# A change to a kernel

A Trainium2 kernel in raw Bass. Each change is traced through the code before it is run; then its result is given, and at the end why.

## The inputs

From the reference program:

~~~python
D_MODEL = 1024
BATCH = 1
SEQ = 512
DEPTH = 2
N_MIXERS = 2
N_CONV = (DEPTH + 1) // 2
N_ATTN = DEPTH // 2
CONV_WIDTH = 31
N_HEADS = 8
HEAD_DIM = D_MODEL // (2 * N_HEADS)
V_DIM = 2 * HEAD_DIM
Q_BLOCK = 128
NUM_BUCKETS = 32
MAX_EXACT = NUM_BUCKETS // 2
MAX_DISTANCE = 128
D_FF = int(math.ceil(8 * D_MODEL / 3 / 256) * 256)
PLE_DIM = 256
EPS = 1e-6
CHUNK = 64
A_HEADS = 8
A_HEAD_DIM = 64
A_WIDTH = A_HEADS * A_HEAD_DIM
IDX_HEADS = 8
IDX_DIM = 64
TOPK_MAX = 256
B_WIDTH = 512
B_GROUPS = 8
SHORT_CONV = 3
C_WIDTH = 512
POOL_WINDOWS = (2, 4, 8, 16)
C_GROUPS = len(POOL_WINDOWS)
C_GROUP_DIM = C_WIDTH // C_GROUPS
D_HEADS = 8
D_NOPE = 64
D_ROPE = 32
D_V = 64
Q_LORA = 384
KV_LORA = 256
ROPE_BASE = 10000.0
D_FF_2 = 2816
FFN_CONV = 3
LN_EPS = 1e-5
RMS_EPS = 1e-6
DN_ALPHA = (2 * DEPTH) ** 0.25
DN_BETA = (8 * DEPTH) ** -0.25
NEG = -1e30
EVEN_IN = sum(EVEN_SIZES)
EVEN_OUT = A_WIDTH + B_WIDTH
ODD_SIZES = (C_WIDTH, Q_LORA, KV_LORA, D_ROPE)
N_ODD = DEPTH // 2
def setup_inputs(seed=0):
    out = dict(first_inputs(seed))
    for name, value in second_inputs(seed + 1).items():
        if name != "x":
            out[name + "_2"] = value
    return out
def setup_inputs(seed=0):
    import zlib
    import numpy as np
    out = dict(_drawn_inputs(seed))
    spreads = {}
    factors = {'attn_lambda_k2': 2.992,
     'ple_norm_g': 3.713,
     'ada_b_2': 3.18,
     'ln_mix_g_2': 3.728,
     'ln_mix_b_2': 3.979,
     'ln_ffn_g_2': 3.982,
     'ln_ffn_b_2': 4.013,
     'q_norm_g_2': 8.0,
     'w_uq_2': 4.317,
     'kv_norm_g_2': 8.0}
    for name, (base, spread) in spreads.items():
        noise = np.random.default_rng([zlib.crc32(name.encode()), seed]).standard_normal(out[name].shape)
        drawn = base * np.exp(spread * noise) if base else spread * noise
        out[name] = __import__('jax').numpy.asarray(drawn.astype(out[name].dtype))
    for name, factor in factors.items():
        out[name] = (out[name] * factor).astype(out[name].dtype)
    return out
~~~

## The kernel

This version passes the check below. Parts that the changes do not touch are left out, as marked.

~~~python
import math
from contextlib import ExitStack
import concourse.bass as bass
import numpy as np
from concourse import mybir
F32 = mybir.dt.float32
F32R = mybir.dt.float32r
ALU = mybir.AluOpType
ACT = mybir.ActivationFunctionType
AX = mybir.AxisListType
P = 128
S = 512
# ... lines 13 to 15 left out
FF = 2816
FC = FF // P
HC = FC // 2
# ... lines 19 to 22 left out
HEADS = 8
# ... lines 24 to 27 left out
NEG = -1e30
# ... lines 29 to 50 left out
CONST_WIDTHS = [("ident", P), ("flip", P), ("ones", P), ("ones64", P), ("key_fold", P), ("chunkmask", P),
                ("ahead", P), ("first_counts", 64), ("fold", 32), ("eps", 2), ("zero", 1)]
# ... lines 53 to 66 left out
def plan_slots():
    stages, loads, tiles_after, split_no, width = {}, [], [], [], []
    tiles = splits = 0
    def stage(name, slots, tiles_of_slot, transfers=1):
        nonlocal tiles, splits
        stages[name] = (len(loads), slots, tiles)
        for j in range(slots):
# ... lines 74 to 79 left out
            width.append(HC * P if down else WIDTHS.get(name, SLOT))
    def ffn(n):
        for part in "ab":
            stage(f"up{n}{part}", HC, 2, 2)
# ... lines 84 to 140 left out
    def next(self, sem, n=1):
# ... lines 142 to 147 left out
        self.engine, self.sem = engine, sem
# ... lines 149 to 151 left out
        self.base += self.local
        self.local, self.per = 0, per
    def step(self, st):
        assert self.local in (0, self.per), self.local
        self.local = 0
        self.step_base = st.at(lambda j: j * self.per)
    def end(self, n):
        assert self.local == self.per, self.local
        self.base += n * self.per
        self.local = self.step_base = 0
    def __call__(self, instruction, open_=0):
        instruction.then_inc(self.sem, 1)
        self.local += 1
        self.engine.wait_ge(self.sem, self.base + self.step_base + self.local - open_)
def build(nc, a, out):
    stages, landed_due, tiles_after, split_no, slot_width, hi_free = plan_slots()
    n_slots = len(slot_width)
    with ExitStack() as ctx:
        place = [-(-nc.sbuf_base // 32) * 32]
        def region(floats, *tensors):
            made = [nc.alloc_sbuf_tensor_at(name, [P, n_], dt, offset=place[0] + 4 * at) for name, at, n_, dt in tensors]
            place[0] += -(-4 * floats // 32) * 32
            return made if len(made) > 1 else made[0]
        def sb(name, width, dt=F32):
            return region(width, (name, 0, width, dt))
        def sem(name):
            return ctx.enter_context(nc.semaphore(name))
        pairs = [region(SLOT, (f"weight_raw{s}", 0, SLOT, F32), (f"weight_lo{s}", 0, SLOT, F32R)) for s in range(RING)]
        raw, w_lo = [r for r, _ in pairs], [l for _, l in pairs]
# ... lines 181 to 189 stand in the diff
        p_sb, p_lo, p_hi = region(4 * S, ("p_sb", 0, 4 * S, F32), ("p_lo", 0, 2 * S, F32R), ("p_hi", 2 * S, 2 * S, F32R))
        mod = sb("mod", 96)
        small = sb("small", 64)
        ada_rows = sb("ada_rows", 6 * D // TURN)
        norm_gain, norm_shift = sb("norm_gain", 3 * DC), sb("norm_shift", 3 * DC)
        ps = ctx.enter_context(nc.psum_tensor("ps", [P, 8, S], F32))
        bias_rows = nc.dram_tensor("bias_rows", [HEADS, 640], F32).ap()
        def chunk(t, c, n=1):
            return t[:, c * S:(c + n) * S]
        third_wo = stages["wo"][0] + 2
        def w_hi(k):
            return act_hi[:, 0:SLOT] if k == third_wo else hi_ring[k % HI_RING]
        def pcol(name, i=0):
            at = PARAM_AT[name] + i
            return par[:, at:at + 1]
        def pcol_at(name, st, f):
            if st.counter is None:
                return pcol(name, f(st.first))
            return par[:, bass.ds(st.at(lambda j: PARAM_AT[name] + f(j)), 1)]
        def chunk_at(t, st, f):
            if st.counter is None:
                return chunk(t, f(st.first))
            return t[:, bass.ds(st.at(lambda j: f(j) * S), S)]
        def const(name, width=None):
# ... lines 214 to 220 stand in the diff
        rinv = [chunk(tmp, 4), chunk(tmp, 5)]
        act_tmp = [chunk(tmp, 6), chunk(tmp, 7)]
        ada_acc = arena[:, 0:D]
        ada_turned = arena[:, D:2 * D]
        ada_slot = [arena[:, (6 + s) * D:(7 + s) * D] for s in range(2)]
        conv_out = arena[:, 0:DC * S]
        WP = sum((b + 1) * P for b in range(NB))
        p_off = [sum((x + 1) * P for x in range(b)) for b in range(NB)]
# ... lines 229 to 235 stand in the diff
            "dsa": [arena[:, 5120:5120 + WP], arena[:, 5120 + WP:5120 + 2 * WP]],
            "mla": [arena[:, 5632:5632 + WP], arena[:, 5632 + WP:5632 + 2 * WP]],
        }
        def cut(t, at, n_):
            return t[:, at:at + n_]
        pt_even = [cut(p_sb, 0, 512), cut(p_sb, 512, 384), cut(p_sb, 896, 256), cut(p_sb, 1152, 128)]
        pt_rest = [cut(p_sb, 1280, 384), cut(p_sb, 1664, 256), cut(p_sb, 1920, 128)]
        TURNED = {
            "diff": [pt_even, [cut(act, 21 * S, 512), cut(arena, 7680, 384), cut(tmp, 2 * S, 256), cut(arena, 8064, 128)]],
            "dsa": [pt_even, [cut(arena, 7680, 512)] + pt_rest],
            "mla": [pt_even, [cut(arena, 3072, 512)] + pt_rest],
        }
        def probs(kind, g, comp, b):
            at = comp * WP + p_off[b]
            return MAPS[kind][g % 2][:, at:at + (b + 1) * P]
        def probs_t(kind, g, kc):
            return TURNED[kind][g % 2][kc]
        PADW = CONV - 1 + S
        conv_in = [act[:, i * PADW:(i + 1) * PADW] for i in range(3)]
        side_at = 3 * PADW
        side_acc = [act[:, side_at + i * S:side_at + (i + 1) * S] for i in range(2)]
        side_prod = [act[:, side_at + i * S:side_at + (i + 1) * S] for i in range(2, 5)]
        diag_at = side_at + 5 * S
        early_taps, late_taps = sum(PE_TAPS[:5]), sum(PE_TAPS[5:])
        diag_early, diag_late = arena[:, DC * S:DC * S + early_taps * P], act[:, diag_at:diag_at + late_taps * P]
        pe_base = [sum(PE_TAPS[:c]) for c in range(DC)]
        side_base = [sum(SIDE_TAPS[:c]) for c in range(DC)]
        side_adds = [sum(SIDE_TAPS[:c]) - c for c in range(DC + 1)]
        def tap_diag(c, t):
            at = pe_base[c] + t
            src, at = (diag_early, at) if c < 5 else (diag_late, at - early_taps)
            return src[:, at * P:(at + 1) * P]
        def tap_columns(c0, c1):
            at = PARAM_AT["conv_dw_w"]
            return [par[:, at + c * CONV:at + c * CONV + PE_TAPS[c]] for c in range(c0, c1)]
        E_Q, E_K, E_QI, E_KI, E_CV, E_SC = 0, 4, 8, 12, 13, 17
        e_pad = act[:, 20 * S:20 * S + 2 + S]
        def even_q(g):
            return chunk(act, (E_QI if g % 2 else E_Q) + g // 2)
        def even_k(g):
            return [rinv[0], rinv[1], sum1, sum2][g // 2] if g % 2 else chunk(act, E_K + g // 2)
        def distance_rows(g):
            return slice(0, 64) if g % 2 else slice(64, P)
        square_sum_bank = ps[:, 5]
        full_bank = [ps[:, 5], ps[:, 7]]
        index_w = small[:, 0:32]
        index_raw = rinv[0]
        POOLW = 16 + S
        pool_in = [act[:, 16 * S + g * POOLW:16 * S + (g + 1) * POOLW] for g in range(4)]
        lat = [arena[:, 3072 + i * S:3072 + (i + 1) * S] for i in range(5)]
        key_parts = act[:, 16 * S + 4 * POOLW:17 * S + 4 * POOLW]
        nmax = small[:, 32:40]
        rowsum = small[:, 40:48]
        rowinv = small[:, 48:56]
        lam = small[:, 56:64]
        cond = small[:, 0:8]
        qkv_root, value_root = sum2, small[:, 8:12]
        landed = [sem(f"weights_landed{s}") for s in range(RING)]
        ada_landed = [sem(f"ada_landed{s}") for s in range(2)]
        inputs_landed = sem("inputs_landed")
        x_landed = [sem(f"x_landed{c}") for c in range(DC)]
# ... lines 297 to 303 stand in the diff
        tile_used = sem("tile_used")
        h_ready = sem("h_ready")
        squared = sem("squared")
        summed = sem("summed")
        stat_done = sem("stat_done")
        half_chain = sem("half_chain")
        x_free = sem("x_free")
        mean_done = sem("mean_done")
        sums_ready = sem("sums_ready")
        var_stat = sem("var_stat")
        h_new = sem("h_new")
        mean_copied = sem("mean_copied")
        centred = sem("centred")
        gains_ready = sem("gains_ready")
        odd_ready, index_ready = sem("odd_ready"), sem("index_ready")
        even_copied, rows_landed = sem("even_copied"), sem("rows_landed")
        index_copied, index_turned = sem("index_copied"), sem("index_turned")
        lat_ready = sem("lat_ready")
        key_turned = sem("key_turned")
        key_folded = sem("key_folded")
        key_copied = sem("key_copied")
        var_done = sem("var_done")
        rinv_done = sem("rinv_done")
        t_ready = sem("t_ready")
        hi_done = sem("hi_done")
        x_ready = sem("x_ready")
        w_rounded = sem("w_rounded")
        w_ready = sem("w_ready")
        p_rounded, p_ready = sem("p_rounded"), sem("p_ready")
# ... lines 333 to 387 left out
        def _(sp):
            n = Tally()
            for c in range(DC):
                sp.dma_start(chunk(h, c), a["x_t"][c * P:(c + 1) * P]).then_inc(x_landed[c], 16)
                if c == 3:
                    sp.dma_start(con[:], a["consts"]).then_inc(con_landed, 16)
            sp.dma_start(par[:], a["params"]).then_inc(par_landed, 16)
            def load(name, sources, unroll=4, only=None):
                k0, slots, _ = stages[name]
                def body(st):
                    s = (k0 + st.first) % RING
                    if k0 + st.first >= RING:
                        sp.wait_ge(tile_done, st.at(lambda j: tiles_after[k0 + j - RING]))
                    for dst, src in sources(st, raw[s]):
                        sp.dma_start(dst, src).then_inc(landed[s], 16)
# ... lines 403 to 405 left out
                run_steps(sp, slots, body, unroll, peel=4)
# ... lines 407 to 422 left out
            def ffn(i, gate, up, dn, at_b=0):
                for z, part in enumerate("ab"):
                    first = z * HC * P
                    load(f"up{i}{part}", pair(gate, up, first, at_b + first))
                    load(f"down{i}{part}", plain(dn[first:first + HC * P], 0, HC, P))
            for j in range(DC):
                load("pw1", pair(a["conv_w_pw1"], a["conv_w_pw1"], 0, D), only=j)
                if j == 0:
                    sp.dma_start(v_sb[0:BUCKETS, 0:HEADS], a["rel_bias"]).then_inc(inputs_landed, 16)
                    sp.dma_start(v_sb[0:BUCKETS + 1, 8:648], a["bucket_of"]).then_inc(inputs_landed, 16)
            sp.wait_ge(bias_sb, 1)
            sp.dma_start(bias_rows, act[0:HEADS, 20 * S:20 * S + 640]).then_inc(bias_stored, 16)
            load("pw2", plain(a["conv_w_pw2"]))
            sp.dma_start(p_sb[:, 0:2 * S].rearrange("p (c n) -> p c n", c=2), a["p_t"][0].rearrange("(c p) n -> p c n", p=P)).then_inc(p_landed, 16)
# ... lines 437 to 443 left out
            def load_bias(hd):
                if hd >= 2:
                    sp.wait_ge(max_done, 2 * NB * (hd - 1))
                sp.dma_start(bias_tab[hd % 2], bass.AP(bias_rows.tensor, hd * 640, [[1, P], [1, S]])).then_inc(bias_landed[hd % 2], 16)
            for u in range(4):
                load_unit(u)
            sp.wait_ge(bias_stored, 16)
            sp.wait_ge(mod_ready, n.next(mod_ready))
            load_bias(0)
            load_bias(1)
            for hd, units in ((2, (4, 5)), (3, (6, 7)), (4, (8,)), (5, (9, 10)), (6, (11,))):
                for u in units:
                    load_unit(u)
                load_bias(hd)
            load("wo", plain(a["attn_w_o"]), only=0)
            load("wo", plain(a["attn_w_o"]), only=1)
            load_bias(7)
            load("wo", plain(a["attn_w_o"]), only=2)
            load("wo", plain(a["attn_w_o"]), only=3)
            sp.wait_ge(tile_done, stages["wo"][2] + 1)
            sp.dma_start(p_sb[:, 0:2 * S].rearrange("p (c n) -> p c n", c=2), a["p_t"][1].rearrange("(c p) n -> p c n", p=P)).then_inc(p_landed, 16)
            ffn(1, a["ffn_w_gate"][1], a["ffn_w_up"][1], a["ffn_w_down"][1])
            load("ple1", pair(a["ple_w_gate"][1], a["ple_w_proj"][1], kb=2))
            def load_rows(heads):
                for g in heads:
                    r = distance_rows(g)
                    sp.dma_start(even_q(g)[r], a["position"][r, 0:S]).then_inc(rows_landed, 16)
                    sp.dma_start(even_k(g)[r], a["position"][r, (1 + g) * S:(2 + g) * S]).then_inc(rows_landed, 16)
            load_rows(range(0, HEADS, 2))
            w = a["ev_w_in"]
            load("e_index", plain(w, 1536))
            def key_and_w(st, slot):
                to = slot[:, 0:DC * 136].rearrange("p (c n) -> p c n", c=DC)
                wr = w.rearrange("(c p) n -> p c n", p=P)
                return [(to[:, :, 0:64], wr[:, :, 2048:2112]), (to[:, :, 64:128], wr[:, :, 2048:2112]),
# ... lines 479 to 485 stand in the diff
            load("e_v", plain(w, 1024))
            load("e_conv", pair(w, w, 2632, 3144))
            load("e_gate", plain(w, 2120))
            load("e_out", plain(a["ev_w_out"]))
            sp.wait_ge(tile_done, stages["e_out"][2] + 1)
            sp.dma_start(rope_tab, a["late"][:, HEADS * P:]).then_inc(tables_landed, 16)
            ffn(2, a["ffn_w_up2"][0], a["ffn_w_up2"][0], a["ffn_w_down2"][0], at_b=FF)
            load("o_in", plain(a["od_w_in"]))
            load("o_uq", plain(a["w_uq"], 0, 3))
            load("o_ukv", lambda st, slot: [(k_by(slot, 2, D), a["w_ukv"].rearrange("(c p) n -> p c n", p=P))])
            load("o_pool", lambda st, slot: [(k_by(slot, 4, P), a["pool_w"].rearrange("g c d -> c g d"))])
            load("o_out", plain(a["od_w_out"]))
            ffn(3, a["ffn_w_up2"][1], a["ffn_w_up2"][1], a["ffn_w_down2"][1], at_b=FF)
            for c in range(DC):
                sp.wait_ge(h_out, c + 1)
                sp.dma_start(out[c * P:(c + 1) * P], chunk(h, c)).then_inc(out_stored, 16)
            sp.wait_ge(out_stored, 16 * DC)
        @block.tensor
        def _(pe):
            n = Tally()
            pe.sem_inc(tile_used, BANKS)
            pe.wait_ge(con_landed, 16)
            def slot_of(name, st):
                k0 = stages[name][0]
                k = k0 + st.first
                pe.wait_ge(w_ready, st.at(lambda j: split_no[k0 + j]))
                return w_hi(k), w_lo[k % RING]
            def raw_slot(name, j=0):
                k = stages[name][0] + j
# ... lines 515 to 594 left out
            def stage_down(name):
                t0 = stages[name][2]
                x0 = n.take(x_ready, HC)
                def body(st):
                    w = slot_of(name, st)
                    bank = open_tile(t0, st, 1, 0)
                    for k in range(HC):
                        if k in (0, HC - 1):
                            pe.wait_ge(x_ready, x0 + (HC - 1 if k == 0 else HC))
                        mm = product(bank, halves(w, lambda t: t[:, k * P:(k + 1) * P]),
                                     (chunk(act_hi, k), chunk(act_lo, k)), k == 0, k == HC - 1)
# ... lines 606 to 629 left out
            def mod_vector():
                pe.wait_ge(ada_summed, n.next(ada_summed))
                rows = ada_rows.rearrange("p (c q) -> p c q", q=4)
                for q in range(4):
                    mm = pe.matmul(ps[q * TURN:(q + 1) * TURN, 6, 0:48], const("fold"), rows[:, :, q], start=True, stop=True)
                mm.then_inc(mod_done, 1)
            def values(name):
                t0 = stages[name][2]
                def body(st):
                    w = slot_of(name, st)
                    for i in range(2):
                        bank = open_tile(t0, st, 2, i)
                        for b in range(2):
                            for k in range(DC):
                                mm = product(bank[:, b * 256:(b + 1) * 256],
                                             halves(xu(k), lambda t: t[:, tok(2 * i + b)]),
                                             halves(w, lambda t: t[:, k * 256:(k + 1) * 256]), k == 0, k == DC - 1)
                        mm.then_inc(tile_done, 1)
                run_steps(pe, stages[name][1], body, 4)
            def attention(kind, behind_first=None):
                G = HEADS
                kind_no = ("diff", "dsa", "mla").index(kind)
                turned_at, inverse_at = 2 * G * kind_no, G * kind_no
                e0, m0 = n.take(exp_done, 4 * G), 4 * G * (kind_no + 1)
                c0, p0 = n.take(o_copied, G // 2), n.take(spread_copied, G // 2)
                def score(g, b):
                    nk = (b + 1) * P
                    seen = nk - 64
                    if g > 0 and kind == "dsa":
                        pe.wait_ge(max_done, m0 + 4 * (g - 1) + b + 1)
                    elif g > 0:
                        pe.wait_ge(exp_done, e0 + 4 * (g - 1) + b + 1)
# ... lines 662 to 668 stand in the diff
                                       start=True, stop=True)
                    mm.then_inc(scores_ready, 1)
                def turn(g, chunks):
                    if chunks[0] == 0:
                        pe.wait_ge(exp_done, e0 + 4 * (g + 1))
                    for kc in chunks:
                        if g > 0 or kc >= 2:
                            copied = (turned_act, turned_dve, turned_dve, turned_act)[kc]
                            pe.wait_ge(copied, turned_at + 2 * g + kc // 2)
                        for b in range(kc, NB):
                            mm = pe.transpose(ps[:, kc % 2, (b - kc) * P:(b - kc + 1) * P],
                                              probs(kind, g, 0, b)[:, kc * P:(kc + 1) * P],
                                              ident)
                        mm.then_inc(turned, 1)
                def spread(a):
                    pe.wait_ge(inv_done, inverse_at + a + 2)
                    if a > 0:
                        pe.wait_ge(spread_copied, p0 + a // 2)
                    for b in range(NB):
                        for g in (a, a + 1):
                            r0, at = 64 * (g % 2), 4 * (g % 2) + b
                            mm = pe.matmul(ps[r0:r0 + 64, 3, tok(b)], rowinv[:, at:at + 1].to_broadcast([P, 64]), ident,
                                           start=True, stop=True)
                    mm.then_inc(sums_spread, 1)
                def weigh(a):
                    pe.wait_ge(turned_dve, 2 * (a + 2) + turned_at)
                    pe.wait_ge(turned_act, 2 * (a + 2) + turned_at)
                    if a > 0:
                        pe.wait_ge(o_copied, c0 + a // 2)
                    for kc in range(NB):
# ... lines 699 to 902 left out
                mm = product(bank, halves(w, lambda t: t[:, k * 136:k * 136 + P]), xu(k), k == 0, k == DC - 1)
            mm.then_inc(tile_done, 1)
            bank = open_tile(t0, Step(0), 2, 1)
            for k in range(DC):
                mm = product(bank, halves(w, lambda t: t[:, k * 136 + 8:(k + 1) * 136]), xu(k), k == 0, k == DC - 1)
            mm.then_inc(tile_done, 1)
            pe.wait_ge(index_copied, 1)
            for b in range(NB):
                mm = pe.transpose(ps[:, 7, tok(b)], index_raw[:, tok(b)], ident)
            mm.then_inc(index_turned, 1)
            pe.wait_ge(index_ready, 1)
            item = 0
            for b in range(1, NB):
                for hd in range(HEADS):
                    if item >= 4:
                        pe.wait_ge(relu_used, item - 3)
                    r = slice(64 * (hd % 2), 64 * (hd % 2) + 64)
                    pe.matmul(ps[:, 4 + item % 4, 0:(b + 1) * P], q_chunk(E_QI + hd // 2)[r, tok(b)],
                              q_chunk(E_KI)[r, 0:(b + 1) * P], start=True, stop=True).then_inc(scores_ready, 1)
                    item += 1
            stage_gemm("e_qk", wait=False)
            def gate_slot(j):
                t0 = stages["e_gate"][2]
                w = slot_of("e_gate", Step(j))
                for i in range(2):
                    bank = open_tile(t0, Step(j), 2, i)
                    for k in range(DC):
                        mm = product(bank, plain_cols(w, i, k), xu(k), k == 0, k == DC - 1)
                    mm.then_inc(tile_done, 1)
            values("e_v")
# ... lines 933 to 939 stand in the diff
                gate_slot(1)
                pe.wait_ge(tile_used, stages["e_out"][2] + BANKS)
            attention("dsa", gate_behind_scores)
            stage_gemm("e_out", order=(4, 5, 6, 7, 0, 1, 2, 3))
            residual_stat("e_out")
            for part in "ab":
                stage_gemm(f"up2{part}", wait=part == "a")
                stage_down(f"down2{part}")
            residual_stat("down2b")
            def lat_stats(chunks):
                for i in chunks:
                    pe.wait_ge(squared, n.next(squared))
                    pe.matmul(ps[:, 4 if i < 3 else 5], ones, sq[i % 2], start=i in (0, 3), stop=i in (2, 4)).then_inc(stat_done, 1)
            def behind_input(j):
                if j in (1, 2):
                    lat_stats((2 * j - 2, 2 * j - 1))
                if j == 3:
                    lat_stats((4,))
                    pe.wait_ge(key_turned, 1)
                    pe.matmul(ps[:, 6], key_fold, key_parts, start=True, stop=True).then_inc(key_folded, 1)
            stage_gemm("o_in", behind=behind_input)
            t0 = stages["o_uq"][2]
            pe.wait_ge(lat_ready, 3)
            for j in range(4):
                w = raw_slot("o_uq", j)
                for i in range(2):
                    bank = open_tile(t0, Step(j), 2, i)
                    for k in range(3):
                        mm = pe.matmul(bank, w[:, k * 256 + i * P:k * 256 + (i + 1) * P], lat[k], start=k == 0, stop=k == 2)
# ... lines 969 to 1000 left out
        def _(dve):
# ... lines 1002 to 1179 left out
            def up_stage(i, part):
                t0 = stages[f"up{i}{part}"][2]
                a0, y0, i0, x0 = [n.take(s_, HC) for s_ in (act_done, t_ready, hi_done, x_ready)]
                jj = (lambda j: j) if part == "a" else (lambda j: j + HC + 2)
# ... lines 1184 to 1186 left out
                def body(st):
# ... lines 1188 to 1198 left out
                    low(t, chunk_at(act_hi, st, lambda j: j), chunk_at(act_lo, st, lambda j: j), st.at(lambda j: i0 + j + 1))
                ada_link.begin(2)
                run_steps(dve, HC, body, 4)
                ada_link.end(HC)
# ... lines 1203 to 1205 left out
            def up_conv_stage(i, layer, part):
                t0 = stages[f"up{i}{part}"][2]
                a0, i0, x0 = n.take(act_done, 3 * HC), n.take(hi_done, HC), n.take(x_ready, HC)
                n.take(t_ready, HC)
                z = 0 if part == "a" else HC
                def body(st):
                    link.step(st)
                    par_ = st.first % 2
                    tiles = [(act_tmp[par_], z), (rinv[par_], FC + z)]
# ... lines 1215 to 1226 left out
                    low(sq[par_], chunk_at(act_hi, st, lambda j: j), chunk_at(act_lo, st, lambda j: j), st.at(lambda j: i0 + j + 1))
                link.begin(4)
                run_steps(dve, HC, body, 4)
                link.end(HC)
# ... lines 1231 to 1281 left out
            def qkv_attention():
# ... lines 1283 to 1300 left out
                def logits(g, blocks):
# ... lines 1302 to 1307 left out
                    for b in blocks:
                        for comp in range(2):
                            nk, at = (b + 1) * P, 384 - b * P
                            dve.wait_ge(scores_ready, n.next(scores_ready))
                            dve.tensor_tensor_reduce(probs("diff", g, comp, b), ps[:, 4 + comp, 0:nk], bias_tab[g % 2][:, at:at + nk], -1.0, 3e38,
# ... lines 1313 to 1517 left out
            for i in range(2):
                if i == 0:
                    dve.wait_ge(bias_stored, 16)
                for part in "ab":
# ... lines 1522 to 1525 left out
                    def late_steps(c):
                        if c in (1, 4):
                            ada_link.begin(0)
                            ada_step(i, Step(HC + c // 4), lambda j: j)
# ... lines 1530 to 1551 left out
            for b in range(1, NB):
                nk = (b + 1) * P
                sc = scores[b][:, 0:nk]
                for hd in range(HEADS):
# ... lines 1556 to 1558 left out
                    rel = ps[:, 4 + i % 4, 0:nk]
# ... lines 1560 to 1564 left out
                link(dve.tensor_tensor(sc[:, nk - P:nk], sc[:, nk - P:nk], chunkmask, ALU.add))
            n.take(scores_ready, 3 * HEADS)
            link(dve.tensor_copy(masks[:, 0:P], chunkmask))
            best = small[:, 32:40]
            rounds = [(b, r) for b in range(1, NB) for r in range(TOPK // 8)]
            def topk_rounds(count):
                for _ in range(min(count, len(rounds))):
                    b, r = rounds.pop(0)
                    nk = (b + 1) * P
                    sc = scores[b][:, 0:nk]
                    link(dve.max(best, sc))
                    link(dve.match_replace(sc, best, sc, TAKEN))
                    if r == TOPK // 8 - 1:
                        m = masks[:, b * S:b * S + nk]
                        link(dve.tensor_scalar(m, sc, TAKEN, 1.0, ALU.is_equal, ALU.subtract))
                        link(dve.tensor_scalar(m, m, -NEG, None, ALU.mult))
                        link(dve.tensor_tensor(m[:, nk - P:nk], m[:, nk - P:nk], chunkmask, ALU.add))
            topk_rounds(40)
            t0 = stages["e_conv"][2]
            link(dve.memset(e_pad[:, 0:2], 0.0))
            a0 = n.take(act_done, 4)
            dve.wait_ge(even_copied, 20)
            for j in range(4):
                bank = one_tile(t0 + 2 * j + 1)
                dve.wait_ge(act_done, a0 + j + 1)
                link(dve.tensor_tensor(e_pad[:, 2:], act_tmp[j % 2], bank, ALU.mult))
                dve.sem_inc(tile_used, 2)
                y = chunk(act, E_CV + j)
                link(dve.tensor_scalar(y, e_pad[:, 0:S], pcol("ev_conv_w", j * 3), None, ALU.mult))
                for t in (1, 2):
                    link(dve.scalar_tensor_tensor(y, e_pad[:, t:t + S], pcol("ev_conv_w", j * 3 + t), y, ALU.mult, ALU.add))
                topk_rounds(2)
            mixer_gains()
            t0 = stages["e_gate"][2]
            def gated(t):
                y = chunk(act, E_CV + t)
                link(dve.tensor_tensor(y, one_tile(stages["e_gate"][2] + t), y, ALU.mult))
                dve.sem_inc(tile_used, 1)
                dve.sem_inc(t_ready, 1)
            gated(0)
            gated(1)
            i0, _ = n.take(hi_done, 4), n.take(x_ready, 4)
            n.take(t_ready, 4)
            def gated_low(g, first=i0):
                if g == 0:
                    gated(2)
                    gated(3)
# ... lines 1612 to 1617 stand in the diff
            for part in "ab":
                up_conv_stage(2, 0, part)
                residual(f"down2{part}", gate=40, first=part == "a", sums=part == "b")
            ln_apply(h)
            link.begin(0)
            n.take(squared, 5)
            t0 = stages["o_in"][2]
            for i in range(5):
                link(dve.tensor_copy(lat[i], one_tile(t0 + i)))
                dve.sem_inc(tile_used, 1)
            dve.wait_ge(tables_landed, 32)
            link(dve.tensor_tensor(key_parts, one_tile(t0 + 5), rope_tab[:, S:2 * S], ALU.mult))
            dve.sem_inc(tile_used, 1)
            dve.sem_inc(key_turned, 1)
            sums_of = [tmp[:, 2 * S:2 * S + POOLW], tmp[:, 6 * S:6 * S + POOLW]]
            first = small[:, 0:16]
            def pool_input(g):
                link(dve.memset(pool_in[g][:, 0:16], 0.0))
                link(dve.tensor_copy(pool_in[g][:, 16:], one_tile(stages["o_in"][2] + 6 + g)))
                dve.sem_inc(tile_used, 1)
            def pool_means(g):
                win = WINDOWS[g]
                src, k = pool_in[g], 1
                while k < win:
                    dst = sums_of[(k.bit_length() - 1) % 2]
                    lo = 2 * k - 1
                    link(dve.tensor_tensor(dst[:, lo:], src[:, lo:], src[:, lo - k:POOLW - k], ALU.add))
                    src, k = dst, 2 * k
                x = pool_in[g][:, 16:]
# ... lines 1647 to 1788 left out
        def _(sc):
# ... lines 1790 to 1806 left out
            def split(k):
# ... lines 1808 to 1815 left out
                sc.activation(w_hi(slot)[:, 0:width], raw[slot % RING][:, 0:width], ACT.Copy).then_inc(w_rounded, 1)
# ... lines 1817 to 1819 left out
            def high(dst, src):
                sc.activation(dst, src, ACT.Copy).then_inc(hi_done, 1)
# ... lines 1822 to 1825 left out
            def residual(name, ln, per=2, gain=None):
# ... lines 1827 to 1834 left out
                else:
                    s0 = n.take(summed, 9)
                    n.take(x_ready, DC)
                    def operand_high(c):
                        sc.activation(chunk(u_hi, c), chunk(h, c), ACT.Copy, scale=pcol(gain[0], gain[1] + c)).then_inc(hi_done, 1)
# ... lines 1840 to 1880 left out
            def ln(eps, src, func, gain, shift, then=None, last=False, beside=None):
# ... lines 1882 to 1884 left out
                sc.activation(sum1, ps[:, 4], ACT.Copy, scale=-1.0 / D).then_inc(mean_copied, 1)
# ... lines 1886 to 1944 left out
            def swiglu(i, part):
                name = f"up{i}{part}"
                y0 = n.take(t_ready, HC)
                n.take(x_ready, HC)
                gate = scaled_gates(ACT.Silu, HC)
                jj = (lambda j: j + 1) if part == "a" else (lambda j: j + HC + 3)
                def body(st):
# ... lines 1952 to 1954 left out
                    high(chunk_at(act_hi, st, lambda j: j), sq[st.first % 2])
                    if part == "a" or st.first < HC - 1:
                        ada_load(i, st, jj)
                run_steps(sc, HC, body, 4, tail=2)
            def conv_taps(i, layer, part):
                name = f"up{i}{part}"
                t0 = stages[name][2]
                y0 = n.take(t_ready, HC)
                n.take(x_ready, HC)
                h0 = n.take(h_ready, HC)
                z = 0 if part == "a" else HC
                sc.wait_ge(tile_used, BANKS + t0)
                def body(st):
                    for k, (y, at) in enumerate([(act_tmp[st.first % 2], z), (rinv[st.first % 2], FC + z)]):
                        bank = tile_ready(st, lambda j: t0 + 2 * j + k)
                        tap = pcol_at("ffn_conv_w", st, lambda j: layer * 132 + (at + j) * 3 + 2)
                        sc.activation(y, bank, ACT.Copy, scale=tap).then_inc(act_done, 1)
# ... lines 1972 to 1976 left out
                    high(chunk_at(act_hi, st, lambda j: j), sq[st.first % 2])
                run_steps(sc, HC, body, 4, tail=2)
            def attention(kind, beside):
# ... lines 1980 to 1992 left out
                def turned_copy(g, kc):
# ... lines 1994 to 1996 left out
                    sc.activation(probs_t(kind, g, kc), ps[:, kc % 2, 0:(NB - kc) * P], ACT.Copy).then_inc(turned_act, 1)
                for g in range(G + 2):
# ... lines 1999 to 2010 left out
                    if g % 2 == 0 and g >= 2:
# ... lines 2012 to 2014 left out
                        sc.activation(sq[0], ps[:, 3], ACT.Copy).then_inc(spread_copied, 1)
# ... lines 2016 to 2019 left out
            def qkv_attention():
# ... lines 2021 to 2035 left out
                def turned_out(g, kc):
# ... lines 2037 to 2039 left out
                    sc.activation(probs_t("diff", g, kc), ps[:, turned_bank(g, kc), 0:(NB - kc) * P], ACT.Copy).then_inc(turned_act, 1)
# ... lines 2041 to 2126 left out
            for c in range(DC):
# ... lines 2128 to 2134 left out
                for i in range(SIDE_TAPS[c]):
# ... lines 2136 to 2145 left out
                    sc.activation(side_prod[m % 3], x, ACT.Copy, scale=tap).then_inc(side_ready, 1)
# ... lines 2147 to 2151 left out
            for i in range(2):
# ... lines 2153 to 2155 left out
                sc.activation(p_hi[:], p_sb[:, 0:2 * S], ACT.Copy).then_inc(p_rounded, 1)
                for j in range(DC):
                    split_after(f"down{i}a", Step(j))
                    if j in (3, 7):
                        ada_load(i, Step(HC + 1 + j // 4), lambda j: j)
# ... lines 2161 to 2193 left out
                def operand_high(c):
                    sc.activation(chunk(u_hi, c), chunk(h, c), ACT.Copy, scale=pcol("attn_norm_g", c)).then_inc(hi_done, 1)
# ... lines 2196 to 2211 left out
                operand_high(DC - 1)
                ln_table_ahead()
                link.begin(0)
                sc.wait_ge(stat_done, n.next(stat_done))
                inverse_root(ps[:, 4], 1.0 / D, eps_rms, qkv_root, done=token_root)
                qkv_attention()
                residual("wo", False, gain=("ffn_norm_g", DC))
            splits("e_index")
            splits("e_keyw")
            for i in range(3 * HEADS):
                nk = (i // HEADS + 2) * P
                sc.wait_ge(scores_ready, 4 * 2 * HEADS + i + 1)
                sc.activation(ps[:, 4 + i % 4, 0:nk], ps[:, 4 + i % 4, 0:nk], ACT.Relu).then_inc(relu_done, 1)
            sc.wait_ge(tile_used, BANKS + stages["e_qk"][2])
            for t in range(8):
                bank, to = tile_ready(Step(0), lambda _: stages["e_qk"][2] + t), even_q if t < 4 else even_k
                for r in range(2):
                    rows = slice(64 * r, 64 * r + 64)
                    sc.activation(to(2 * (t % 4) + r)[rows], bank[rows], ACT.Copy, scale=64 ** -0.5 if t < 4 else 1.0).then_inc(tile_used if r else even_copied, 1)
                sc.wait_ge(tile_used, BANKS + stages["e_qk"][2] + t + 1)
                sc.sem_inc(even_copied, 1)
                if t % 2:
                    split_after("e_qk", Step(t // 2))
            vv = v_sb[:, 0:NB * S].rearrange("p (b n) -> p b n", b=NB)
            for t in range(4):
                bank = tile_ready(Step(0), lambda _: stages["e_v"][2] + t)
                sc.activation(vv[:, 2 * (t % 2):2 * (t % 2) + 2, t // 2 * 256:(t // 2 + 1) * 256],
                              bank.rearrange("p (b n) -> p b n", b=2), ACT.Copy).then_inc(tile_used, 1)
                sc.wait_ge(tile_used, BANKS + stages["e_v"][2] + t + 1)
# ... lines 2241 to 2246 stand in the diff
                bank = tile_ready(Step(0), lambda _: t0 + 2 * j)
                sc.wait_ge(tile_used, BANKS + t0 + 2 * j - 2)
                sc.activation(act_tmp[j % 2], bank, ACT.Copy).then_inc(act_done, 1)
                split_after("e_conv", Step(j))
            splits("e_gate")
            n.take(x_ready, 4)
            y0 = n.take(t_ready, 4)
            def gated_high(g, first=y0):
                if g in (1, 2):
                    sc.wait_ge(tile_done, stages["e_out"][2])
                    for t in (2 * g - 2, 2 * g - 1):
                        sc.wait_ge(t_ready, first + t + 1)
                        high(chunk(u_hi, 4 + t), chunk(act, E_CV + t))
            attention("dsa", gated_high)
            mixer_ln(0, "ln_mix", 0, residual("e_out", True))
            conv_taps(2, 0, "a")
            splits("down2a")
            conv_taps(2, 0, "b")
            mixer_ln(1, "ln_ffn", 0, residual("down2b", True, 1))
            link.begin(0)
            t0 = stages["o_in"][2]
            st0 = n.take(stat_done, 5)
            def lat_square(i):
                sc.wait_ge(tile_used, BANKS + t0 + i + 1)
                if i >= 2:
                    sc.wait_ge(stat_done, st0 + i - 1)
                sc.activation(sq[i % 2], lat[i], ACT.Square).then_inc(squared, 1)
            split_after("o_in", Step(0))
            lat_square(0)
# ... lines 2276 to 2286 left out
            for hd in range(HEADS):
                sc.activation(act[NOPE:P, (8 + hd) * S:(9 + hd) * S], ps[NOPE:P, 6], ACT.Copy).then_inc(key_copied, 1)
# ... lines 2289 to 2303 left out
def constant_arrays():
# ... lines 2305 to 2308 left out
    key_fold = np.zeros((P, P), np.float32)
    for i in range(2 * ROPE):
        key_fold[i, NOPE + i] = key_fold[NOPE + i, NOPE + i] = 1.0
    chunkmask = np.where((p[:, None] < 64) & (p[None, :] >= 64), np.float32(NEG), np.float32(0))
    ahead = -2.0 * np.maximum(p[None, :] - p[:, None], 0).astype(np.float32)
    counts = np.concatenate([1.0 / np.minimum(np.arange(16) + 1, w) for w in WINDOWS]).astype(np.float32)
    cols = [ident, ident[::-1], np.ones((P, P), np.float32), ones64, key_fold, chunkmask, ahead,
# ... lines 2316 to 2318 left out
    slopes = np.concatenate([ident * np.float32(2.0 ** (-8.0 * (i + 1) / HEADS)) for i in range(HEADS)], axis=1)
# ... lines 2320 to 2333 left out
    late = np.ascontiguousarray(np.concatenate([slopes, q_table, k_table], axis=1), dtype=np.float32)
# ... lines 2335 to 2341 left out
    return {"consts": consts, "late": late, "position": position, "bucket_of": bucket_of}
# ... lines 2343 to 2400 left out
~~~

## The check

Each version is built for the chip and then run in the instruction-level simulator with its race detector on. The run must end, and the outputs must be finite and agree with the reference within bounds. A version can fail by a data race, a semaphore race, a deadlock, NaN or inf, wrong values, a read of memory that it has not written, or a refusal by the build. The simulator fills memory that was never written with NaN and refuses most reads of bytes that still belong to an earlier tile.

## Change 1, to the kernel above

~~~diff
--- before.py
+++ after.py
@@ -181,9 +181,9 @@
         hi_ring = [sb(f"weight_hi{s}", SLOT, F32R) for s in range(HI_RING)]
         h = sb("h", DC * S)
         u_hi, u_lo = sb("u_hi", DC * S, F32R), sb("u_lo", DC * S, F32R)
-        act, act_hi, act_lo = region(FC * S, ("act", 0, FC * S, F32), ("act_hi", 0, HC * S, F32R),
-                                     ("act_lo", HC * S, HC * S, F32R))
-        arena = sb("arena", 8192)
+        act, act_hi, act_lo, ahead = region(FC * S, ("act", 0, FC * S, F32), ("act_hi", 0, HC * S, F32R),
+                                            ("act_lo", HC * S, HC * S, F32R), ("ahead", 21 * S + P, P, F32R))
+        arena, slopes = region(8192, ("arena", 0, 8192, F32), ("slopes", 4096, HEADS * P, F32R))
         tmp = sb("tmp", 8 * S)
         par = sb("par", N_PARAMS)
         con = sb("con", N_CONSTS)
@@ -214,7 +214,7 @@
             at = CONST_AT[name]
             return con[:, at:at + (width or dict(CONST_WIDTHS)[name])]
         ident, flip, ones, ones64 = const("ident"), const("flip"), const("ones"), const("ones64")
-        key_fold, chunkmask, ahead = const("key_fold"), const("chunkmask"), const("ahead")
+        key_fold, chunkmask, ahead_raw = const("key_fold"), const("chunkmask"), const("ahead")
         eps_rms, eps_ln = con[:, CONST_AT["eps"]:CONST_AT["eps"] + 1], con[:, CONST_AT["eps"] + 1:CONST_AT["eps"] + 2]
         sq = [chunk(tmp, 0), chunk(tmp, 1)]
         sum1, sum2 = chunk(tmp, 2), chunk(tmp, 3)
@@ -229,7 +229,7 @@
         v_sb = arena[:, 0:4096]
         bias_tab = [arena[:, 4096 + s * S:4096 + (s + 1) * S] for s in range(2)]
         masks = arena[:, 2048:4096]
-        slopes = arena[:, 4096:5120]
+        slopes_raw = arena[:, 5120:6144]
         rope_tab = arena[:, 2048:3072]
         MAPS = {
             "diff": [arena[:, 5120:5120 + 2 * WP], act[:, 16 * S:16 * S + 2 * WP]],
@@ -297,7 +297,7 @@
         par_landed, con_landed = sem("par_landed"), sem("con_landed")
         p_landed = sem("p_landed")
         bias_landed = [sem(f"bias_landed{s}") for s in range(2)]
-        tables_landed = sem("tables_landed")
+        tables_landed, tables_rounded = sem("tables_landed"), sem("tables_rounded")
         bias_stored = sem("bias_stored")
         out_stored = sem("out_stored")
         tile_done = sem("tile_done")
@@ -479,7 +479,7 @@
                         (to[:, :, 128:136], wr[:, :, 2112:2120])]
             load("e_keyw", key_and_w)
             sp.wait_ge(mod_ready, n.next(mod_ready))
-            sp.dma_start(slopes, a["late"][:, 0:HEADS * P]).then_inc(tables_landed, 16)
+            sp.dma_start(slopes_raw, a["late"][:, 0:HEADS * P]).then_inc(tables_landed, 16)
             load("e_qk", plain(w, 0))
             sp.wait_ge(scores_ready, 8 * HEADS + 3 * HEADS)
             load_rows(range(1, HEADS, 2))
@@ -662,7 +662,7 @@
                     bank = ps[:, 4 + b, 0:nk]
                     if kind == "dsa":
                         pe.matmul(bank, even_q(g)[:, tok(b)], even_k(g)[:, 0:nk], start=True, stop=False)
-                        mm = pe.matmul(bank[:, nk - P:nk], slopes[:, g * P:(g + 1) * P], ahead, start=False, stop=True)
+                        mm = pe.matmul(bank[:, nk - P:nk], slopes[:, g * P:(g + 1) * P], ahead[:], start=False, stop=True)
                     else:
                         pe.matmul(bank[:, 0:seen], q_chunk(g)[:, tok(b)], q_chunk(8 + g)[:, 0:seen], start=True, stop=True)
                         mm = pe.matmul(bank[64:P, seen:nk], q_chunk(g)[:, b * P + 64:(b + 1) * P], q_chunk(8 + g)[:, seen:nk],
@@ -933,7 +933,7 @@
             stage_gemm("e_conv", wait=False)
             gate_slot(0)
             pe.wait_ge(relu_used, 3 * HEADS)
-            pe.wait_ge(tables_landed, 16)
+            pe.wait_ge(tables_rounded, 2)
             pe.wait_ge(rows_landed, 32 * HEADS)
             pe.wait_ge(even_copied, 20)
             def gate_behind_scores():
@@ -1612,6 +1612,7 @@
                 if g in (2, 3):
                     for t in (2 * g - 4, 2 * g - 3):
                         low_u(4 + t, first + t + 1, chunk(act, E_CV + t))
+            dve.wait_ge(tables_rounded, 1)
             attention("dsa", gated_low)
             residual("e_out", gate=16)
             ln_apply(h)
@@ -2241,6 +2242,9 @@
                 sc.sem_inc(even_copied, 1)
                 if t % 2:
                     split_after("e_v", Step(t // 2))
+            sc.wait_ge(tables_landed, 16)
+            sc.activation(slopes[:], slopes_raw, ACT.Copy).then_inc(tables_rounded, 1)
+            sc.activation(ahead[:], ahead_raw, ACT.Copy).then_inc(tables_rounded, 1)
             sc.wait_ge(relu_used, 3 * HEADS)
             t0 = stages["e_conv"][2]
             for j in range(4):
~~~

### Trace

1. Hunks in order.
 - `act` region gains `ahead`, F32R, floats 21*S+P for P. `arena` becomes a region with `slopes`, F32R, floats 4096..5120.
 - The constant is renamed `ahead_raw`.
 - `slopes_raw` is arena 5120..6144.
 - New semaphore `tables_rounded`.
 - The SP DMA targets `slopes_raw`.
 - The dsa score matmul reads `slopes` and `ahead[:]`.
 - PE waits `tables_rounded` 2 in place of `tables_landed` 16.
 - DVE waits `tables_rounded` 1 before `attention("dsa", ...)`.
 - Scalar waits `tables_landed` 16 after the e_v copies, then issues two rounding copies.

2. Layout. FC*S = 22*512 = 11264 floats. `ahead` is 10752+128 = 10880..11008, inside the region. `slopes` is 1024 floats at 4096, inside 8192. `region` computes `place[0] + 4 * at` and advances by the same total as `sb("arena", 8192)`, so no tensor moves and no space is added. It returns a list when there are several tensors, and both unpackings match: four names and two.

3. Does `ahead` share bytes with something live in the dsa phase? `e_pad` is act 10240..10754, which ends 126 floats below 10880. Q, K, QI, KI and CV are chunks 0..16. `E_SC` = 17 with score blocks b = 1..3 points to chunks 17..19, ending at 10240. TURNED "dsa" uses p_sb and arena 7680..8192. The "diff" turned copy at act 21*S and the `bias_sb` rows (10240..10880) belong to earlier phases. Nothing printed in this phase touches 10880..11008.

4. Are the older users of those bytes finished? `act_lo` is floats 5632..11264, so its chunk 10 (10752..11264) holds the last low operand of down1b and covers `ahead`. Scalar writes `ahead` after `tile_ready` on the last e_v tile. PE produces that tile after the down1b matmuls, and the Trainium skill's TensorE page says that matmuls complete in program order. Scalar is therefore behind those reads.

5. Are the later users behind the reads? The next `act_lo` chunk 10 is written in up2a, after `residual("e_out")`, whose tiles PE issues after the dsa attention. `slopes` bytes 4096..5120 are next covered by `lat` (3072 + i*512, up to 5632) in o_in, later still. Both follow the score matmuls through tile semaphores.

6. The slopes DMA now lands in arena 5120..6144. Its earlier use is MAPS "diff" [0], 5120..7680, read by PE transposes during layer 1's attention. SP has since waited for `tile_done` of wo plus 1, then slot reuse through ffn(1), ple1 and e_index, then `mod_ready`. The old maps are dead. `ada_slot` begins at 6*1024 = 6144, exactly where `slopes_raw` ends. `ada_acc` and `ada_turned` stay below 2048, `masks` below 4096. The index scores are at act 17..19 by step 3, not in this range; their defining line is left out, but `E_SC` has no other printed use.

7. Who overwrites `slopes_raw`? MAPS "dsa" [0] is arena 5120..6400, so the first score blocks of head 0 land on it: block 0 at 5120..5248, block 1 at 5248..5504, block 2 at 5504..5888, block 3 at 5888..6400. Head 1 uses 6400..7680. Could DVE write block 0 while Scalar still reads the raw slopes? `dve.wait_ge(tables_rounded, 1)` stands directly before the call, and the first increment rides on the activation that reads `slopes_raw`, so it fires on its completion. Scalar's own exponentials come later on its queue and depend on PE scores that need 2. That overlap is ordered. DVE's earlier top-k work writes act and `masks` only.

8. Counting `tables_rounded`: from 0, the slopes copy makes 1 and the ahead copy makes 2. Both increments come from one engine, a strict FIFO by the skill's PSUM page. PE's 2 needs both; DVE's 1 can only be met once the first is done. No other increment or clear is printed.

9. `tables_landed`: slopes gives 16, rope gives 32. Can rope satisfy Scalar's wait for 16? SP issues rope after `tile_done` of e_out plus 1. PE reaches e_out after passing `tables_rounded` 2, which follows Scalar's wait. The rope increment is ordered after it. DVE's later wait for 32 still has both DMAs.

10. Is there a cycle? SP issues slopes before loading e_qk, without waiting for Scalar beyond slot waits. Scalar's wait stands after the e_v copies and before e_conv's. PE produces e_v, then e_conv, whose weights Scalar has split in `split_after("e_qk")` and `split_after("e_v")` or splits as it goes; Scalar's new wait needs only a DMA issued much earlier. SP's `scores_ready` wait of 88 comes after the slopes DMA. DVE's wait comes after `gated(0)` and `gated(1)`, which need PE's gate slot 0 before the PE wait. Scalar does not need anything that DVE produces after its new wait in order to reach the two copies. No loop closes.

11. Source of `ahead_raw`: `con`, loaded once. PE waits `con_landed` 16 at its start and Scalar follows PE tiles, so the bytes are visible. The copy covers all 128 partitions and 128 columns, and the slopes copy 1024 by 1024, so every byte that PE reads is written under the F32R name.

12. Operand legality. The second matmul has both operands F32R, produced by ACT.Copy to an F32R tensor, the same form as `w_hi` and `act_hi`. The first matmul keeps both F32. They accumulate in an F32 bank: the first covers columns 0..nk with start, the second covers nk-128..nk without it. The written-bits are set there, so it adds. M is 128, so the wider quadrant behaviour for float32r changes nothing.

13. Values. `slopes` holds identity scaled by 2^-1 to 2^-8, powers of two, exact after rounding. `ahead` holds -2*d with d up to 127, at most 254 in size, needing 7 significant bits. Each product column has a single nonzero term, so the bias is unchanged to the bit under any rounding that keeps a bfloat16-sized mantissa.

14. Riskiest access: DVE's first map write over `slopes_raw`, closed by `dve.wait_ge(tables_rounded, 1)`. Second is `ahead` next to `e_pad`, closed by the offset 21*S + P. The remaining doubt is in left-out lines that might use arena 5120..6144 or act 10880..11008. The forecast is that the version runs clean and agrees with the reference.

Verdict before the run: it passes the check (chance of passing: 88 in 100).

### Result

The version passed the check.

## Why change 1 passed

A near version was refused by the build:

~~~text
ValueError: only gpsimd can initiate dmas that cast (dtypes that differ, or float32r to float32r), but attempted to cast in_=AP(tensor=DRamTensorHandle(name='in_late', shape=VecI64([128, 2048]), dtype=dt.float32r, base_partition=0, manual_sbuf_range=None, manual_base_name=None, donated_from=None), offset=0, ap=[[2048, 128], [1, 1024]], const_val=None, runtime_checks=(), dep_tracking_offset=None) to out=AP(tensor=SBTensorHandle(name='arena_65', shape=VecI64([128, 8192]), dtype=dt.float32r, base_partition=0, manual_sbuf_range=(159872, 192640), manual_base_name='arena', donated_from=None), offset=4096, ap=[[8192, 128], [1, 1024]], const_val=None, runtime_checks=(), dep_tracking_offset=None)
[cut]
~~~

From that version to this one (the hunks that bear on the fault; one other is left out):

~~~diff
--- before.py
+++ after.py
@@ -182,7 +182,7 @@
         h = sb("h", DC * S)
         u_hi, u_lo = sb("u_hi", DC * S, F32R), sb("u_lo", DC * S, F32R)
-        act, act_hi, act_lo = region(FC * S, ("act", 0, FC * S, F32), ("act_hi", 0, HC * S, F32R),
-                                     ("act_lo", HC * S, HC * S, F32R))
-        arena = sb("arena", 8192)
+        act, act_hi, act_lo, ahead = region(FC * S, ("act", 0, FC * S, F32), ("act_hi", 0, HC * S, F32R),
+                                            ("act_lo", HC * S, HC * S, F32R), ("ahead", 21 * S + P, P, F32R))
+        arena, slopes = region(8192, ("arena", 0, 8192, F32), ("slopes", 4096, HEADS * P, F32R))
         tmp = sb("tmp", 8 * S)
         par = sb("par", N_PARAMS)
@@ -215,5 +215,5 @@
             return con[:, at:at + (width or dict(CONST_WIDTHS)[name])]
         ident, flip, ones, ones64 = const("ident"), const("flip"), const("ones"), const("ones64")
-        key_fold, chunkmask, ahead = const("key_fold"), const("chunkmask"), const("ahead")
+        key_fold, chunkmask, ahead_raw = const("key_fold"), const("chunkmask"), const("ahead")
         eps_rms, eps_ln = con[:, CONST_AT["eps"]:CONST_AT["eps"] + 1], con[:, CONST_AT["eps"] + 1:CONST_AT["eps"] + 2]
         sq = [chunk(tmp, 0), chunk(tmp, 1)]
@@ -230,5 +230,5 @@
         bias_tab = [arena[:, 4096 + s * S:4096 + (s + 1) * S] for s in range(2)]
         masks = arena[:, 2048:4096]
-        slopes = arena[:, 4096:5120]
+        slopes_raw = arena[:, 5120:6144]
         rope_tab = arena[:, 2048:3072]
         MAPS = {
@@ -480,5 +480,5 @@
             load("e_keyw", key_and_w)
             sp.wait_ge(mod_ready, n.next(mod_ready))
-            sp.dma_start(slopes.bitcast(F32R), a["late"][:, 0:HEADS * P].bitcast(F32R)).then_inc(tables_landed, 16)
+            sp.dma_start(slopes_raw, a["late"][:, 0:HEADS * P]).then_inc(tables_landed, 16)
             load("e_qk", plain(w, 0))
             sp.wait_ge(scores_ready, 8 * HEADS + 3 * HEADS)
@@ -663,6 +663,5 @@
                     if kind == "dsa":
                         pe.matmul(bank, even_q(g)[:, tok(b)], even_k(g)[:, 0:nk], start=True, stop=False)
-                        mm = pe.matmul(bank[:, nk - P:nk], slopes[:, g * P:(g + 1) * P].bitcast(F32R), ahead.bitcast(F32R),
-                                       start=False, stop=True)
+                        mm = pe.matmul(bank[:, nk - P:nk], slopes[:, g * P:(g + 1) * P], ahead[:], start=False, stop=True)
                     else:
                         pe.matmul(bank[:, 0:seen], q_chunk(g)[:, tok(b)], q_chunk(8 + g)[:, 0:seen], start=True, stop=True)
@@ -935,5 +934,5 @@
             gate_slot(0)
             pe.wait_ge(relu_used, 3 * HEADS)
-            pe.wait_ge(tables_landed, 16)
+            pe.wait_ge(tables_rounded, 2)
             pe.wait_ge(rows_landed, 32 * HEADS)
             pe.wait_ge(even_copied, 20)
@@ -1614,4 +1613,5 @@
                     for t in (2 * g - 4, 2 * g - 3):
                         low_u(4 + t, first + t + 1, chunk(act, E_CV + t))
+            dve.wait_ge(tables_rounded, 1)
             attention("dsa", gated_low)
             residual("e_out", gate=16)
@@ -2243,4 +2243,7 @@
                 if t % 2:
                     split_after("e_v", Step(t // 2))
+            sc.wait_ge(tables_landed, 16)
+            sc.activation(slopes[:], slopes_raw, ACT.Copy).then_inc(tables_rounded, 1)
+            sc.activation(ahead[:], ahead_raw, ACT.Copy).then_inc(tables_rounded, 1)
             sc.wait_ge(relu_used, 3 * HEADS)
             t0 = stages["e_conv"][2]
~~~

The easiest place to break was getting `slopes` into a form that a float32r matmul may read. The near version did it in the transfer: `sp.dma_start(slopes.bitcast(F32R), a["late"][:, 0:HEADS * P].bitcast(F32R))`. The build refused it with "only gpsimd can initiate dmas that cast (dtypes that differ, or float32r to float32r)". Its operands match that line: 1024 columns of `in_late`, and `arena` at offset 4096. The DMA page agrees: a float32r source is read as float32, so a float32r destination always casts, and a cast belongs to GpSimd.

This version keeps the SP transfer plain float32: `sp.dma_start(slopes_raw, a["late"][:, 0:HEADS * P])`. `slopes_raw` is a view of the F32 `arena`. Scalar then makes the float32r copies with `sc.activation(slopes[:], slopes_raw, ACT.Copy)` and the same for `ahead`, so the matmul's operands are written under that dtype.

The added stage brings its own hazards, and these lines close them. `sc.wait_ge(tables_landed, 16)` precedes the copy. `pe.wait_ge(tables_rounded, 2)` needs both copies. `dve.wait_ge(tables_rounded, 1)` holds attention back until `slopes_raw` at 5120 to 6144 has been read, since head 0's maps cover 5120 to 6400.

The trace in hindsight. The forecast was right. Steps 7 to 9 decided the ordering, and step 12 the matmul operands. No step tested the dtypes of the SP transfer, which is what the near version's build refused.

Step 7 is false in "DVE's earlier top-k work writes act and `masks` only": `dve.max(best, sc)` writes `small[:, 32:40]`. The conclusion stands.

Step 11 is false in "the slopes copy 1024 by 1024": it covers 128 partitions by 1024 columns, which is still all of `slopes`.

Step 10's "without waiting for Scalar beyond slot waits" leaves out `sp.wait_ge(mod_ready, n.next(mod_ready))` directly before the DMA; who raises it is not printed.

Steps 4 to 6 omit that `bias_tab` held 4096 to 5120 before `slopes`. The location of the index scores rested on `E_SC` and left-out lines. The pass, with the race detector on, settles these doubts for the simulator; the chip is not run.

To carry over. When a matmul operand fed by a DMA becomes float32r, check the dtype on both sides of the transfer and its issuing engine. If a rounding copy is added instead, check that readers of the copy and later writers of the raw bytes both wait for it.
